# A change to a kernel

A Trainium2 kernel in Tile for eight cores. Each change is traced through the code before it is run; then its result is given, and at the end why.

## The inputs

From the reference program:

~~~python
D_MODEL = 1024
BATCH = 1
SEQ = 2048
DEPTH = 1
GDN_HEAD_DIM = 128
GDN_WIDTH = D_MODEL // 2
GDN_HEADS = GDN_WIDTH // GDN_HEAD_DIM
GDN_CONV = 4
CHUNK = 64
SC_WIDTH = D_MODEL - GDN_WIDTH
SC_GROUPS = 8
SC_CONV = 3
MIX_WIDTH = GDN_WIDTH + SC_WIDTH
IN_COLS = 4 * GDN_WIDTH + 2 * GDN_HEADS + 3 * SC_WIDTH
N_MEM = 256
XATTN_HEADS = 4
XATTN_HEAD_DIM = D_MODEL // XATTN_HEADS
D_FF = ((8 * D_MODEL + 3 * 256 - 1) // (3 * 256)) * 256
EPS = 1e-6
kernel_name = "hybrid_gdn_shortconv_memxattn_block"
_drawn_inputs = setup_float32
def setup_float32(seed: int = 0) -> dict:
    key = jax.random.key(0)
    ks = jax.random.split(key, 24)
    f32 = jnp.float32
    L = DEPTH
    def dense(k, fan_in, shape):
        return jax.random.normal(k, shape, f32) * (fan_in ** -0.5)
    def gain(k, n):
        return 1.0 + 0.02 * jax.random.normal(k, (L, n), f32)
    dt = jnp.exp(jax.random.uniform(ks[5], (L, GDN_HEADS), f32, np.log(1e-3), np.log(1e-1)))
    return {
        "x": jax.random.normal(ks[0], (BATCH, SEQ, D_MODEL), f32),
        "mem": jax.random.normal(ks[1], (BATCH, N_MEM, D_MODEL), f32),
        "norm_mix_g": gain(ks[2], D_MODEL),
        "w_in": dense(ks[3], D_MODEL, (L, D_MODEL, IN_COLS)),
        "conv_qkv_w": dense(ks[4], GDN_CONV, (L, GDN_CONV, 3 * GDN_WIDTH)),
        "a_log": jnp.log(jax.random.uniform(ks[6], (L, GDN_HEADS), f32, 1.0, 16.0)),
        "dt_bias": dt + jnp.log(-jnp.expm1(-dt)),
        "gdn_norm_g": gain(ks[7], GDN_HEAD_DIM),
        "conv_sc_w": dense(ks[8], SC_CONV, (L, SC_CONV, SC_WIDTH)),
        "sc_norm_g": gain(ks[9], SC_WIDTH),
        "w_out": dense(ks[10], MIX_WIDTH, (L, MIX_WIDTH, D_MODEL)),
        "norm_x_g": gain(ks[11], D_MODEL),
        "norm_mem_g": gain(ks[12], D_MODEL),
        "w_xq": dense(ks[13], D_MODEL, (L, D_MODEL, D_MODEL)),
        "w_xk": dense(ks[14], D_MODEL, (L, D_MODEL, D_MODEL)),
        "w_xv": dense(ks[15], D_MODEL, (L, D_MODEL, D_MODEL)),
        "w_xo": dense(ks[16], D_MODEL, (L, D_MODEL, D_MODEL)),
        "norm_ffn_g": gain(ks[17], D_MODEL),
        "w_gate": dense(ks[18], D_MODEL, (L, D_MODEL, D_FF)),
        "w_up": dense(ks[19], D_MODEL, (L, D_MODEL, D_FF)),
        "w_down": dense(ks[20], D_FF, (L, D_FF, D_MODEL)),
        "norm_final_g": 1.0 + 0.02 * jax.random.normal(ks[21], (D_MODEL,), f32),
    }
def setup_float32(seed=0):
    import zlib
    import numpy as np
    out = dict(_drawn_inputs(seed))
    spreads = {}
    factors = {'gdn_norm_g': 7.845,
     'sc_norm_g': 4.825,
     'norm_x_g': 8.0,
     'norm_mem_g': 8.0,
     'norm_ffn_g': 4.748,
     'norm_final_g': 2.747}
    for name, (base, spread) in spreads.items():
        noise = np.random.default_rng([zlib.crc32(name.encode()), seed]).standard_normal(out[name].shape)
        drawn = base * np.exp(spread * noise) if base else spread * noise
        out[name] = __import__('jax').numpy.asarray(drawn.astype(out[name].dtype))
    for name, factor in factors.items():
        out[name] = (out[name] * factor).astype(out[name].dtype)
    return out
def setup_inputs():
    return {k: jnp.asarray(v).astype(jnp.bfloat16) for k, v in setup_float32(0).items()}
~~~

## The kernel

This version passes the check below. Parts that the changes do not touch are left out, as marked.

~~~python
import numpy as np
import ml_dtypes
import concourse.bass as bass
import concourse.tile as tile
from concourse import mybir
from concourse.libnrt import PhysicalAddress, get_dma_mask_from_physical, logical_to_physical_core_id
BF = mybir.dt.bfloat16
F32 = mybir.dt.float32
HF = mybir.dt.float16
AF = mybir.ActivationFunctionType
OP = mybir.AluOpType
AX = mybir.AxisListType
GROUPS = [list(range(8))]
EPS = 1e-6
LEVELS = (2, 4, 8, 16, 32, 64)
def input_shard_spec():
    ab = ("core_a", "core_b")
    return {
        "mem": (None, "hbm", None),
        "w_xq": (None, None, ab),
        "w_xk": (None, None, ab),
        "w_xv": (None, None, ab),
        "w_xo": (None, ab, None),
    }
def _constants():
# ... lines 26 to 28 left out
    c["htab"] = np.tile(np.array([[0.0] + [1.0] * 7]), (128, 1))
# ... lines 30 to 33 left out
    def blk(bs):
        b = i // bs
        return (b[:, None] // 2 == b[None, :] // 2) & (b[:, None] % 2 == 1) & (b[None, :] % 2 == 0)
# ... lines 37 to 47 left out
def kernel(tc, ins, outs):
    nc = tc.nc
    PE, ACT, DVE, POOL, SP = nc.tensor, nc.scalar, nc.vector, nc.gpsimd, nc.sync
    out = outs[0]
    pid = nc.partition_id()
    SIG_SET, LOG_SET, SILU_SET = "sigmoid_and_others", "natural_log_exp_and_others", "silu_and_others"
    TABLED = (AF.Exp, AF.Ln, AF.Sigmoid, AF.Silu)
    phase = {"load": None, "uses": []}
    def order(later, earlier):
        tc.add_manual_dep(later.ins, earlier.ins.name,
                          mybir.DependencyInfo(mybir.DependencyClass.NoSync, mybir.DependencyReason.DATA),
                          reason="table order")
    def act_phase(name):
        load = ACT.preload_act_table_set(name)
        for u in phase["uses"]:
            order(load, u)
        if phase["load"] is not None:
            order(load, phase["load"])
        phase["load"], phase["uses"] = load, []
    def act(o, i, f, **kw):
        r = ACT.activation(out=o, in_=i, func=f, **kw)
        if f in TABLED:
            order(r, phase["load"])
            phase["uses"].append(r)
        return r
    def mm(o, l, r, start, stop):
        return PE.matmul(o, l, r, start=start, stop=stop, skip_group_check=True)
    def tt(o, a, b, op, eng=None):
        return (eng or DVE).tensor_tensor(out=o, in0=a, in1=b, op=op)
    def stt(o, a, s, b, op0, op1, **kw):
        return DVE.scalar_tensor_tensor(out=o, in0=a, scalar=s, in1=b, op0=op0, op1=op1, **kw)
    def ts(o, a, s1, op0, s2=None, op1=None, eng=None):
        kw = {} if op1 is None else {"op1": op1}
        return (eng or DVE).tensor_scalar(out=o, in0=a, scalar1=s1, scalar2=s2, op0=op0, **kw)
    from contextlib import ExitStack
    with ExitStack() as es:
        es.enter_context(tc.manual_schedule(engines={mybir.EngineType.PE}))
        P = es.enter_context(tc.sbuf_pool(name="persist", bufs=1))
        WIN = es.enter_context(tc.sbuf_pool(name="win", bufs=6))
        PS = es.enter_context(tc.psum_pool(name="ps", bufs=1))
        def pst(name="mm", bufs=4, shape=(128, 512), dt=F32):
            return PS.tile(list(shape), dt, name=name, tag=name, bufs=bufs)
        early_pool = tc.sbuf_pool(name="early", bufs=1)
        E_ = early_pool.__enter__()
        scratch = P.tile([128, 16384], HF, name="scratch", tag="AB", bufs=1)
        def carve(o, n):
            return scratch[:, o:o + n]
        x = ins["x"]
        xt = P.tile([128, 2, 1024], BF, name="xt")
        xh = E_.tile([3, 1024], BF, name="xh", tag="blk", bufs=2)[:]
# ... lines 98 to 105 left out
        ctile = P.tile([128, call.shape[1]], BF, name="ctile")
# ... lines 107 to 112 left out
        rowsa = E_.tile([56, 128], BF, name="rowsa")
        rowsb = E_.tile([41, 128], BF, name="rowsb")
        pos = {}
        def row_load(tile_, base, r0, nm, n, eng):
            src = ins[nm]
            flat = src[0, :] if len(src.shape) == 2 else src[0, :, :].flatten()
            eng.dma_start(out=tile_[r0:r0 + n, :], in_=flat.rearrange("(r p) -> r p", p=128))
            pos[nm] = base + r0
# ... lines 121 to 124 left out
        def load_win(c0, eng=SP):
            t = WIN.tile([128, 8, 512], BF, name="win")
            for k2 in range(2):
                eng.dma_start(out=t[:, 4 * k2:4 * k2 + 4, :], in_=winv[:, 4 * k2:4 * k2 + 4, c0:c0 + 512])
            return t
        wab = E_.tile([128, 8, 8], BF, name="wab")
# ... lines 131 to 133 left out
        memt = E_.tile([128, 1024], BF, name="memt")
        SP.dma_start(out=memt[:], in_=ins["mem"][0, :, :])
        wqk = WIN.tile([128, 8, 512], BF, name="win")
        wvo = WIN.tile([128, 8, 512], BF, name="win")
        for nm, dst, c0 in (("w_xk", wqk, 256), ("w_xq", wqk, 0), ("w_xv", wvo, 0)):
            SP.dma_start(out=dst[:, :, c0:c0 + 256], in_=ins[nm][0, :, :].rearrange("(k p) n -> p k n", p=128))
        wo = E_.tile([128, 2, 1024], BF, name="wo")
        SP.dma_start(out=wo[:], in_=ins["w_xo"][0, :, :].rearrange("(k p) n -> p k n", p=128))
        wz, wc, wh, wb = [load_win(c0) for c0 in (1536, 2568, 3080, 2056)]
        adt = E_.tile([128, 8], BF, name="adt")
# ... lines 144 to 152 left out
        ones = P.tile([128, 128], BF, name="ones")
        DVE.memset(ones[:], 1.0)
        idh = P.tile([128, 128], HF, name="idh")
        DVE.tensor_copy(idh[:], identb)
        ident = idh[:]
        nident = P.tile([128, 128], HF, name="nident")
        triu = E_.tile([128, 128], F32, name="triu")
        onesf = E_.tile([128, 128], F32, name="onesf")
        POOL.memset(onesf[:], 1.0)
        ts(nident[:], ident, -1.0, OP.mult, eng=POOL)
        YN = []
# ... lines 164 to 171 left out
        mhalf = P.tile([128, 1], F32, name="mhalf")
        DVE.memset(mhalf[:], -0.5)
        epst = P.tile([128, 1], F32, name="epst")
        DVE.memset(epst[:], EPS)
        eps = epst[:, 0:1]
        onet = P.tile([128, 1], F32, name="onet")
# ... lines 178 to 182 left out
        vecs = P.tile([128, 97], F32, name="vecs")
        def vec(nm, j):
            return vecs[:, pos[nm] + j:pos[nm] + j + 1]
        sm = lambda n, w, dt=F32: P.tile([128, w], dt, name=n)
        junk = P.tile([128, 1024], BF, name="junk")
        junk2 = carve(13312, 1024)
        def sum_squares(src, n, name, parts=128, eng=None):
            ss = P.tile([parts, 1], F32, name="ss_" + name)
            if eng is DVE:
                stt(junk2[0:parts, 0:n], src, 1.0, src, OP.mult, OP.mult, accum_out=ss[:])
            else:
                act(junk[0:parts, 0:n], src, AF.Square, accum_out=ss[:])
            return ss
        def rstd_of(ss, n, name, parts=128):
            v = P.tile([parts, 1], F32, name="v_" + name)
            ts(v[:], ss, 1.0 / n, OP.mult, EPS, OP.add, eng=POOL)
            r = P.tile([parts, 1], F32, name="r_" + name)
            tt(r[:], v[:], mhalf[0:parts, :], OP.pow, POOL)
            return r
        def rstd_log(ss, n, name):
            l = P.tile([128, 1], F32, name="l_" + name)
            act(l[:], ss, AF.Ln, scale=1.0 / n, bias=eps)
            r = P.tile([128, 1], F32, name="r_" + name)
            act(r[:], l[:], AF.Exp, scale=-0.5)
            return r
        kdg = carve(14336, 1024).rearrange("p (m t) -> p m t", m=8)
        xnT = E_.tile([128, 8, 260], HF, name="xnT")
# ... lines 210 to 216 left out
        ss3 = E_.tile([128, 3], F32, name="ss3")
        DVE.memset(ss3[:], 1.0)
        hmask = E_.tile([128, 1], F32, name="hmask")
# ... lines 220 to 230 left out
        l3 = E_.tile([128, 3], F32, name="l3")
        act(l3[:, 0:2], ss3[:, 0:2], AF.Ln, scale=1.0 / 1024, bias=eps)
        act(l3[:, 2:3], ss3[:, 2:3], AF.Ln, scale=1.0 / 1024, bias=nb1[:, 0:1])
        r3 = E_.tile([128, 3], F32, name="r3")
        act(r3[:], l3[:], AF.Exp, scale=-0.5)
        dg = []
        for t in range(2):
            d = P.tile([128, 128], HF, name="dg%d" % t)
            ts(d[:], ident, r3[:, 2 * t:2 * t + 1], OP.mult)
            dg.append(d)
        dgh = E_.tile([3, 3], HF, name="dgh")
        stt(dgh[:], ident[0:3, 0:3], r3[0:3, 1:2], hmask[0:3, 0:1].to_broadcast([3, 3]), OP.mult, OP.mult)
        for k in range(8):
# ... lines 244 to 248 left out
            if k % 2:
                act(xnT[:, k, 0:259], pt[:, 0:259], AF.Copy, scale=g)
            else:
                ts(xnT[:, k, 0:259], pt[:, 0:259], g, OP.mult)
        pab = pst("gd", 4)
# ... lines 254 to 258 left out
        ab = E_.tile([128, 2, 8], F32, name="ab")
# ... lines 260 to 262 left out
        nabs = E_.tile([128, 2, 8], F32, name="nabs")
        stt(nabs[:], ab[:], -1.0, ab[:], OP.mult, OP.min)
        e1 = E_.tile([128, 2, 8], F32, name="e1")
        act(e1[:], nabs[:], AF.Exp)
        l1 = E_.tile([128, 2, 8], F32, name="l1")
# ... lines 268 to 271 left out
        sp_ = E_.tile([128, 2, 4], F32, name="sp_")
        stt(sp_[:], ab[:, :, 0:4], 0.0, l1[:, :, 0:4], OP.max, OP.add)
        lnb = E_.tile([128, 2, 4], F32, name="lnb")
        stt(lnb[:], ab[:, :, 4:8], 0.0, l1[:, :, 4:8], OP.min, OP.subtract)
        gneg = E_.tile([128, 2, 4], F32, name="gneg")
# ... lines 277 to 279 left out
        qk = E_.tile([128, 4, 2, 2, 128], HF, name="qk")
        vT = E_.tile([128, 4, 2, 128], HF, name="vT")
        def project_steps(win, m, c0=0, n=259):
            ps = pst("mm", 4)
            for k in range(8):
                mm(ps[:, 0:n], win[:, k, m * 128:(m + 1) * 128], xnT[:, k, c0:c0 + n], k == 0, k == 7)
                if k % 2 and k < 7:
                    yield
            return ps
        def drain(gen):
            while True:
                try:
                    next(gen)
                except StopIteration as e:
                    return e.value
        def project(win, m, dst, c0=0, n=259):
            ps = drain(project_steps(win, m, c0, n))
            if dst is not None:
                act(dst, ps[:, 0:n], AF.Copy)
            return ps
        def conv_start(win, m, wbase, ps=None):
            src = E_.tile([128, 260], F32, name="prt", bufs=4)
            if ps is None:
                ps = project(win, m, None)
            act(src[:, 0:259], ps[:, 0:259], AF.Copy)
            acc = E_.tile([128, 256], F32, name="acc", bufs=8)
            act(acc[:], ps[:, 0:256], AF.Copy, scale=vec("conv_qkv_w", wbase + m))
            return src, acc, wbase + m
        def conv_taps(st, taps=(1, 2, 3)):
            src, acc, j = st
            for tap in taps:
                stt(acc[:], src[:, tap:tap + 256], vec("conv_qkv_w", tap * 12 + j), acc[:], OP.mult, OP.add)
        def conv_sum(ps, j):
            prods = [E_.tile([128, 260], HF, name="kprt", bufs=2) if tap > 1 else E_.tile([128, 256], F32, name="acc", bufs=8)
                     for tap in range(4)]
            acc = prods[0]
            def step(i):
                tap = (0, 2, 1, 3)[i]
                act(prods[tap][:, 0:256], ps[:, tap:tap + 256], AF.Copy, scale=vec("conv_qkv_w", tap * 12 + j))
                if i == 1:
                    tt(acc[:], acc[:], prods[2][:, 0:256], OP.add, POOL)
                if i == 3:
                    tt(prods[1][:], prods[1][:], prods[3][:, 0:256], OP.add, POOL)
                    tt(acc[:], acc[:], prods[1][:], OP.add, POOL)
            for i in range(4):
                later(i // 2, partial(step, i))
            return None, acc, j
        def conv_finish(st, dst, sqs=None, eng=POOL):
            acc = st[1]
            sg = E_.tile([128, 256], F32, name="sgm", bufs=3)
            act(sg[:], acc[:], AF.Sigmoid)
            a3 = acc[:].rearrange("p (c t) -> p c t", c=2)
            s3 = sg[:].rearrange("p (c t) -> p c t", c=2)
            tt(dst, s3, a3, OP.mult, eng)
            if sqs is not None:
                sq = E_.tile([128, 2, 128], BF, name="sq", bufs=4)
                tt(sq[:], dst, dst, OP.mult, eng)
                sqs.append(sq)
        def square_sums(sqs):
            pss = pst("gd", 4)
            for m, sq in enumerate(sqs):
                for c in range(2):
                    mm(pss[:, c * 4 + m:c * 4 + m + 1], sq[:, c, :], ones[:, 0:1], True, True)
            return pss
        def split_rows(src, n, name):
            rsp = E_.tile([128, 2, n], HF, name="rsp" + name)
            ts(rsp[:, 0, :], src, 0.25, OP.mult)
            stt(rsp[:, 1, :], src, 0.25, rsp[:, 0, :], OP.mult, OP.subtract)
            return rsp
        def rows_of(rsp, n, name):
            p = pst("gd", 4, (128, 512), HF)
            PE.transpose(p[0:2 * n, 0:128], rsp[:].rearrange("p a b -> p (a b)"), ident)
            return p
        def rows_copy(p, n, name):
            RT = E_.tile([2 * n, 128], HF, name="RT" + name)
            DVE.tensor_copy(RT[:], p[0:2 * n, 0:128])
            return RT
        sqk = []
        def k_project(m):
            kprt = E_.tile([128, 260], HF, name="kprt", bufs=2)
            project(wk, m, kprt[:, 0:259])
            return kprt
        def k_conv(m, kprt):
            pc = pst("mm", 4)
            for tap in range(4):
                mm(pc[:, 0:256], kdg[:, 4 * (m - 2) + tap, :], kprt[:, tap:tap + 256], tap == 0, tap == 3)
            sg = E_.tile([128, 256], F32, name="sgm", bufs=3)
            act(sg[:], pc[:, 0:256], AF.Sigmoid)
            dst = qk[:, m, :, 0, :]
            tt(dst, pc[:, 0:256].rearrange("p (c t) -> p c t", c=2), sg[:].rearrange("p (c t) -> p c t", c=2), OP.mult)
            sq = E_.tile([128, 2, 128], BF, name="sq", bufs=4)
            tt(sq[:], dst, dst, OP.mult)
            sqk.append(sq)
        k0 = conv_start(wk, 0, 4)
# ... lines 374 to 394 left out
        from collections import deque
        from functools import partial
        fillers = deque()
        bc4 = lambda a: a.unsqueeze(2).to_broadcast([128, 4, 128])
        b4 = lambda a: a.unsqueeze(1).to_broadcast([128, 4, 128])
        r4 = lambda a: a.rearrange("p (h j) -> p h j", h=4)
        paced, pending, clock, manual = deque(), [], [0], [True]
        def later(n, fn):
            if manual[0]:
                pending.append((clock[0] + n, fn))
            else:
                fn()
        def pace(fn, first=False):
            if manual[0]:
                (paced.appendleft if first else paced.append)(fn)
            else:
                fn()
        def run_due():
            while True:
                due = [e for e in pending if e[0] <= clock[0]]
                if not due:
                    return
                pending.remove(due[0])
                due[0][1]()
        def fill(n):
            i = 0
            while n > 0 and fillers:
                if next(fillers[0], 0) == 0:
                    fillers.popleft()
                n -= 1
                clock[0] += 1
                if i in (0, 2) and paced:
                    paced.popleft()()
                i += 1
                run_due()
        def pace_conv(st, dst, sqs=None):
            def step(tap):
                conv_taps(st, (tap,))
                if tap == 3:
                    later(2, lambda: conv_finish(st, dst, sqs))
            for tap in range(1, 4):
                pace(partial(step, tap))
        def flush():
            while paced:
                paced.popleft()()
            clock[0] += 1000
            run_due()
            manual[0] = False
        sqq = []
        def v_piece(m):
            ps = yield from project_steps(wv, m)
            if m < 2:
                st = conv_start(wv, m, 8, ps)
                pace_conv(st, vT[:, m])
            else:
                st = conv_sum(ps, 8 + m)
                later(13, lambda: conv_finish(st, vT[:, m]))
        zg = E_.tile([128, 4, 256], HF, name="zg")
        def z_piece(m):
            ps = yield from project_steps(wz, m, 3, 256)
            zc = E_.tile([128, 260], F32, name="prt", bufs=4)
            act(zc[:, 0:256], ps[:, 0:256], AF.Copy)
            th = E_.tile([128, 256], F32, name="sgm", bufs=3)
            def last():
                act(th[:], th[:], AF.Exp, scale=-1.0)
                tt(zg[:, m, :], zc[:, 0:256], th[:], OP.mult, POOL)
            later(1, lambda: ts(th[:], zc[:, 0:256], -60.0, OP.max))
            later(2, lambda: act(th[:], th[:], AF.Exp, scale=-1.0))
            later(3, lambda: act(th[:], th[:], AF.Ln, bias=onet[:, 0:1]))
            later(4, last)
        mixT = P.tile([128, 8, 256], HF, name="mixT")
        sc = {}
        def c_piece(m):
            ps = yield from project_steps(wc, m)
            sc["c"] = E_.tile([128, 260], F32, name="prt", bufs=4)
            act(sc["c"][:, 0:259], ps[:, 0:259], AF.Copy)
        def h_piece(m):
            ps = yield from project_steps(wh, m)
            ch = E_.tile([128, 260], F32, name="ch", bufs=2)
            hb = E_.tile([128, 260], F32, name="prt", bufs=4)
            act(hb[:, 0:259], ps[:, 0:259], AF.Copy)
            tt(ch[:, 0:259], hb[:, 0:259], sc["c"][:, 0:259], OP.mult, POOL)
            acc = E_.tile([128, 256], F32, name="sacc", tag="acc", bufs=8)
            sc[m] = acc
            def tap_ops(tap):
                stt(acc[:], ch[:, 1 + tap:257 + tap], vec("conv_sc_w", tap * 4 + m), acc[:], OP.mult, OP.add)
            def first():
                act(acc[:], ch[:, 1:257], AF.Copy, scale=vec("conv_sc_w", m))
                for tap in range(1, 3):
                    later(tap, partial(tap_ops, tap))
            later(6, first)
        def b_piece(m):
            ps = yield from project_steps(wb, m, 3, 256)
            y = E_.tile([128, 256], HF, name="y", bufs=4)
            ysq = E_.tile([128, 256], BF, name="ysq", bufs=4)
            if m == 3:
                def last():
                    tt(y[:], ps[:, 0:256], sc[m][:], OP.mult)
                    act(ysq[:], y[:], AF.Square)
                later(6, last)
            else:
                bc = E_.tile([128, 256], F32, name="sgm", bufs=3)
                act(bc[:], ps[:, 0:256], AF.Copy)
                def prod():
                    tt(y[:], bc[:], sc[m][:], OP.mult, POOL)
                    tt(ysq[:], y[:], y[:], OP.mult, POOL)
                later(1 if m < 2 else 5, prod)
            sc["y", m] = (y, ysq)
        def y_norm(m):
            y, ysq = sc["y", m]
            pn = pst("gd", 4)
            mm(pn[:, 0:256], C["g64"], ysq[:], True, True)
            yl = E_.tile([128, 256], F32, name="yl", tag="acc", bufs=8)
            yr = E_.tile([128, 256], HF, name="yr", bufs=2)
            def scaled():
                with tc.high_priority():
                    stt(mixT[:, 4 + m, :], y[:], vec("sc_norm_g", m), yr[:], OP.mult, OP.mult)
            later(1, lambda: act(yl[:], pn[:, 0:256], AF.Ln, scale=1.0 / 64, bias=eps))
            later(2, lambda: act(yr[:], yl[:], AF.Exp, scale=-0.5))
            later(4, scaled)
        memT = E_.tile([128, 8, 128], HF, name="memT")
        KT = E_.tile([128, 2, 128], HF, name="KT")
        VT = E_.tile([128, 2, 128], HF, name="VT")
        WqT = E_.tile([128, 2, 8, 128], BF, name="WqT")
        absend = E_.tile([128, 2048], HF, name="absend")
        g16 = sm("g16", 8)
        def mem_transpose():
            ts(g16[:], vecs[:, pos["norm_x_g"]:pos["norm_x_g"] + 8], 1.0 / 16, OP.mult)
            for k4 in range(2):
                pt = pst("mm", 4)
                for k in range(4):
                    kk = 4 * k4 + k
                    mm(pt[:, k * 128:(k + 1) * 128], memt[:, kk * 128:(kk + 1) * 128], dgm[:], True, True)
                j = pos["norm_mem_g"] + 4 * k4
                tt(memT[:, 4 * k4:4 * k4 + 4, :], r4(pt[:]), bc4(vecs[:, j:j + 4]), OP.mult)
        def mem_kv(dst, src, c0):
            ps = pst("mm", 4)
            for d in range(2):
                for k in range(8):
                    mm(ps[:, d * 128:(d + 1) * 128], src[:, k, c0 + d * 128:c0 + (d + 1) * 128], memT[:, k, :], k == 0, k == 7)
                    if k % 4 == 3 and (d, k) != (1, 7):
                        yield
            act(dst[:], ps[:, 0:256].rearrange("p (d m) -> p d m", d=2), AF.Copy)
        def mem_wq(d):
            if True:
                for k4 in range(2):
                    pt = pst("mm", 4, (128, 512), BF)
                    for k in range(4):
                        PE.transpose(pt[:, k * 128:(k + 1) * 128], wqk[:, 4 * k4 + k, d * 128:(d + 1) * 128], identb)
                    act(WqT[:, d, 4 * k4:4 * k4 + 4, :], r4(pt[:]), AF.Copy)
        def mem_a():
            for k4 in range(2):
                ps = pst("mm", 4)
                for k in range(4):
                    for d in range(2):
                        mm(ps[:, k * 128:(k + 1) * 128], WqT[:, d, 4 * k4 + k, :], KT[:, d, :], d == 0, d == 1)
                    if k == 1:
                        yield
                pace(partial(tt, absend[:, k4 * 512:(k4 + 1) * 512].rearrange("p (k m) -> p k m", k=4), r4(ps[:]),
                             bc4(g16[:, 4 * k4:4 * k4 + 4]), OP.mult), True)
                if k4 == 0:
                    yield
        def mem_b():
            for n in range(2):
                ps = pst("mm", 4)
                for d in range(2):
                    mm(ps[:], VT[:, d, :], wo[:, d, n * 512:(n + 1) * 512], d == 0, d == 1)
                    if d == 0:
                        yield
                act(absend[:, 1024 + n * 512:1024 + (n + 1) * 512], ps[:], AF.Copy)
                if n == 0:
                    yield
        def norm_steps(m):
            y_norm(m)
            return
            yield
        zs = [z_piece(m) for m in range(4)]
        vs = [v_piece(m) for m in range(1, 4)]
        fillers.extend([vs[0], vs[1], mem_kv(KT, wqk, 256), mem_kv(VT, wvo, 0), vs[2], mem_a(), mem_b()])
        cs_, hs_, bs_ = [[f(m) for m in range(4)] for f in (c_piece, h_piece, b_piece)]
        fillers.extend([cs_[0], hs_[0], cs_[1], hs_[1], bs_[0], bs_[1], zs[0], zs[1], norm_steps(0), cs_[2], hs_[2], bs_[2],
                        zs[2], norm_steps(1), zs[3], norm_steps(2), cs_[3], hs_[3], bs_[3]])
        last_tabled = vs[-1]
        act_phase(LOG_SET)
        pq0 = project(wq, 0, None)
# ... lines 580 to 587 left out
        R = E_.tile([128, 16], F32, name="R")
# ... lines 589 to 593 left out
        es4 = E_.tile([128, 4, 8], F32, name="es4")
# ... lines 595 to 603 left out
        RT = rows_copy(prow, 8, "k")
# ... lines 605 to 613 left out
        for c in range(2):
# ... lines 615 to 618 left out
            E = E_.tile([128, 4, 128], HF, name="E", bufs=2)
# ... lines 620 to 622 left out
        sc4 = E_.tile([128, 4, 8], F32, name="sc4")
# ... lines 624 to 633 left out
        dgm = E_.tile([128, 128], HF, name="dgm")
        ts(dgm[:], ident, rmem[:, 0:1], OP.mult)
        v0 = conv_start(wv, 0, 8)
        for c in range(2):
            pu = pst("gd", 4)
            for h in range(4):
                mm(pu[:, h * 128:(h + 1) * 128], T[c][:, h, :], ident, True, False)
                mm(pu[:, h * 128:(h + 1) * 128], ident, ident, False, True)
            act(U[c][:], r4(pu[:]), AF.Copy)
            mem_wq(c)
        for c in range(2):
# ... lines 645 to 652 left out
        def token_side(c, j, src, slot, dst):
            p = pst("mm" if len(j) > 1 else "gd", 4, (128, 512), HF)
            for h in range(4):
                PE.transpose(p[:, h * 128:(h + 1) * 128], src(h), ident)
            if len(j) > 1:
                if c:
                    pace(partial(tt, dst[1], r4(p[:]), bc4(j[1]), OP.mult), True)
                pace(partial(tt, dst[0], r4(p[:]), bc4(j[0]), OP.mult), True)
                if c:
                    pass
                else:
                    for h in range(4):
                        later(4 + h // 2, partial(act, dst[1][:, h, :], p[:, h * 128:(h + 1) * 128], AF.Copy,
                                                  scale=j[1][:, h:h + 1]))
                return
            for i, (s_, d) in enumerate(zip(j, dst)):
                if i == 0 or c:
                    tt(d, r4(p[:]), bc4(s_), OP.mult)
                else:
                    for h in range(4):
                        act(d[:, h, :], p[:, h * 128:(h + 1) * 128], AF.Copy, scale=s_[:, h:h + 1])
        rhs = [carve(6144 + 1024 * c, 1024).rearrange("p (h j) -> p h j", h=4) for c in range(2)]
        KD = [carve(11264 + 512 * c, 512).rearrange("p (h j) -> p h j", h=4) for c in range(2)]
        QD = [E_.tile([128, 4, 128], HF, name="qd%d" % c) for c in range(2)]
        WU = [E_.tile([128, 4, 256], HF, name="wu%d" % c) for c in range(2)]
        for bs in LEVELS:
# ... lines 679 to 681 left out
            with tc.high_priority():
# ... lines 683 to 695 left out
                for c in range(2):
# ... lines 697 to 700 left out
                    if bs > 2:
                        tr = act(T[c][:].rearrange("p h (n s b) -> p h n s b", s=2, b=half)[:, :, :, 0, :],
                            pt[:, c * 256:(c + 1) * 256].rearrange("p (h n b) -> p h n b", h=4, b=half), AF.Copy)
                        if bs == 64:
                            phase["uses"].append(tr)
            fill(4 if bs < 16 else 3)
            with tc.high_priority():
                for c in range(2):
# ... lines 709 to 713 left out
                    tt(us, pu[:, 0:256].rearrange("p (h n b) -> p h n b", h=4, b=bs), us, OP.add)
            fill(4 if bs < 16 else 3)
            if bs == 64:
                while last_tabled in fillers:
                    fill(1)
                assert not paced and vs[-1] not in fillers
                act_phase(LOG_SET)
                hp = tc.high_priority()
                hp.__enter__()
                pssq = square_sums(sqq)
                lssq = sm("lssq", 8)
                act(lssq[:], pssq[:, 0:8], AF.Ln, bias=eps)
                hp.__exit__(None, None, None)
            if bs == 16:
                for c in range(2):
                    token_side(c, (sc4[:, 0, 4 * c:4 * c + 4], sc4[:, 1, 4 * c:4 * c + 4]),
                               lambda h: qk[:, h, c, 0, :], None, (rhs[c][:, :, 0:128], KD[c][:]))
        hp = tc.high_priority()
        hp.__enter__()
        for c in range(2):
            token_side(c, (sc4[:, 2, 4 * c:4 * c + 4],), lambda h: vT[:, h, c, :], None, (rhs[c][:, :, 128:256],))
        hp.__exit__(None, None, None)
        fill(4)
        hp = tc.high_priority()
        hp.__enter__()
        for c in range(2):
            for hh in range(2):
# ... lines 741 to 745 left out
                if hh:
                    act(WU[c][:, 2 * hh:2 * hh + 2, :], src, AF.Copy)
                else:
                    DVE.tensor_copy(WU[c][:, 2 * hh:2 * hh + 2, :], src)
            if c == 0:
                fill(2)
        hp.__exit__(None, None, None)
        hp = tc.high_priority()
        hp.__enter__()
        M1 = E_.tile([128, 4, 128], HF, name="M1")
        B1 = E_.tile([128, 4, 128], HF, name="B1")
        M2T = E_.tile([128, 4, 128], HF, name="M2T")
        for hh in range(2):
# ... lines 759 to 762 left out
            for h2 in range(2):
                h = 2 * hh + h2
                stt(M1[:, h, :], ident, sc4[:, 3, h:h + 1], pm[:, h2 * 256:h2 * 256 + 128], OP.mult, OP.subtract)
            act(B1[:, 2 * hh:2 * hh + 2, :], pm[:].rearrange("p (h e) -> p h e", h=2)[:, :, 128:256], AF.Copy)
        pm2 = pst("gd", 4)
        for h in range(4):
# ... lines 769 to 773 left out
        ts(lrq[:], lssq[:], -0.5, OP.mult, float(-0.5 * np.log(128.0)), OP.add)
        rho = sm("rho", 8)
        tt(rho[:], lrq[:], lamc, OP.add)
        erho = sm("erho", 8)
        act(erho[:], rho[:], AF.Exp)
        rspq = split_rows(rho[:], 8, "q")
        fill(5)
        hp = tc.high_priority()
        hp.__enter__()
        send = carve(12288, 1024).rearrange("p (h j) -> p h j", h=4)
        pmt, pbt = pst("gd", 4), pst("gd", 4)
        for h in range(4):
            sl = slice(h * 128, (h + 1) * 128)
            mm(pmt[:, sl], M1[:, h, :], M2T[:, h, :], True, True)
            mm(pbt[:, sl], M2T[:, h, :], B1[:, h, :], True, False)
            mm(pbt[:, sl], KD[1][:, h, :], WU[1][:, h, 128:256], False, True)
        act(send[:, :, 0:128], r4(pmt[:]), AF.Copy)
        DVE.tensor_copy(send[:, :, 128:256], r4(pbt[:]))
        hp.__exit__(None, None, None)
        flush()
        region.close()
        recv = E_.tile([128, 8, 1024], HF, name="recv")
        with tc.collective(replica_groups=GROUPS, shared_outs=[recv[:]], sems=1) as cc:
            (rs_,) = cc.sems
            cc.remote_dma_broadcast_einops(recv[:], send[:].rearrange("p h e -> p (h e)"), remote_sem=rs_,
                                           repeat="R p f -> S p R f")
            cc.wait_inc(rs_, 16, acquire=[recv[:]])
        fill(6)
        AB = P.tile([128, 2, 8, 1024], HF, name="AB", tag="AB")
        for half in range(2):
            with tc.collective(replica_groups=GROUPS, shared_outs=[AB[:, half]], sems=1) as cc:
                (rs2,) = cc.sems
                cc.remote_dma_broadcast_einops(AB[:, half], absend[:, half * 1024:(half + 1) * 1024], remote_sem=rs2,
                                               repeat="R p f -> S p R f")
# ... lines 808 to 811 left out
        with tc.high_priority():
# ... lines 813 to 815 left out
            for c in (1, 0):
                pkq[c] = pst("gd", 4)
                for h in range(4):
                    mm(pkq[c][:, h * 128:(h + 1) * 128], qk[:, h, c, 0, :], qk[:, h, c, 1, :], True, True)
        fill(2)
        AT_ = {}
        for c in (1, 0):
            with tc.high_priority():
# ... lines 824 to 827 left out
                ET = E_.tile([128, 4, 128], HF, name="E", bufs=2)
                at = E_.tile([128, 4, 128], HF, name="at%d" % c)
# ... lines 830 to 832 left out
            AT_[c] = at
            fill(4)
        PT = E_.tile([128, 4, 2, 128], HF, name="PT")
        P2 = E_.tile([128, 4, 128], HF, name="P2")
        for c in (1, 0):
            with tc.high_priority():
                pp = pst("gd", 4)
                for h in range(4):
                    sl = slice(h * 128, (h + 1) * 128)
                    mm(pp[:, sl], WU[c][:, h, 0:128], AT_[c][:, h, :], True, False)
                    mm(pp[:, sl], QD[c][:, h, :], nident[:], False, True)
                act(P2[:] if c else PT[:, :, 0, :], r4(pp[:]), AF.Copy, scale=-1.0)
        fill(4)
        with tc.high_priority():
            pp = pst("gd", 4)
            for h in range(4):
                mm(pp[:, h * 128:(h + 1) * 128], M1[:, h, :], P2[:, h, :], True, True)
            act(PT[:, :, 1, :], r4(pp[:]), AF.Copy)
        Sh = E_.tile([128, 8, 4, 128], HF, name="Sh")
        rv = recv[:].rearrange("p r (h e) -> p r h e", h=4)
        POOL.memset(Sh[:, 0], 0.0)
        POOL.tensor_copy(Sh[:, 1], rv[:, 0, :, 128:256])
        for r in range(1, 7):
            for hh in range(2):
                ps = pst("gd", 4)
                hs = slice(2 * hh, 2 * hh + 2)
                for h2 in range(2):
                    h = 2 * hh + h2
                    mm(ps[:, h2 * 128:(h2 + 1) * 128], rv[:, r, h, 0:128],
                       rv[:, 0, h, 128:256] if r == 1 else Sh[:, r, h, :], True, True)
                with tc.high_priority():
                    tt(Sh[:, r + 1, hs], ps[:, 0:256].rearrange("p (h e) -> p h e", h=2), rv[:, r, hs, 128:256], OP.add)
                fill(2)
        while cs_[3] in fillers and fillers[0] is not cs_[3]:
            fill(1)
        wov = ins["w_out"][0, :, :].rearrange("(k p) n -> p k n", p=128)
        wout = []
        for n in range(2):
            t = WIN.tile([128, 8, 512], BF, name="win")
# ... lines 872 to 874 left out
        def wout_part(t, n, ks):
            if (t, n) not in pwo:
                pwo[t, n] = pst("mm", 4)
            for k in ks:
                mm(pwo[t, n][:], mixT[:, k, t * 128:(t + 1) * 128], wout[n][:, k, :], k == 4, k == 7)
        Sin = E_.tile([128, 4, 128], HF, name="Sin")
        with tc.high_priority():
            DVE.tensor_copy(Sin[:].rearrange("p h e -> p (h e)").unsqueeze(1),
                            Sh[:].rearrange("p r h e -> p r (h e)")[:, bass.ds(pid, 1), :])
        def wout_all(ks, ts_=(0, 1)):
            for t in ts_:
                for n in range(2):
                    wout_part(t, n, ks)
        fill(2)
        osqs, ozs = [], []
        for hh in range(2):
# ... lines 891 to 897 left out
                mm(po[:, h2 * 256:(h2 + 1) * 256], Sin[:, h, :], PT[:, h].rearrange("p c t -> p (c t)"), False, h2 == 1)
            osq = E_.tile([128, 512], BF, name="osq", bufs=2)
            act(osq[:], po[:], AF.Square)
            oz = E_.tile([128, 512], HF, name="oz", bufs=2)
            tt(oz[:], po[:], zg[:, 2 * hh:2 * hh + 2, :].rearrange("p h t -> p (h t)"), OP.mult)
            osqs.append(osq); ozs.append(oz)
        wout_all((4,))
        fill(4)
        for hh in range(2):
            pn = pst("gd", 4)
            mm(pn[:], ones[:], osqs[hh][:], True, True)
            ol = E_.tile([128, 512], F32, name="ol", tag="blk", bufs=2)
            r = act(ol[:], pn[:], AF.Ln, scale=1.0 / 128, bias=eps)
            if hh:
                order(r, norm_exp)
            orr = E_.tile([128, 512], HF, name="orr", bufs=2)
            norm_exp = act(orr[:], ol[:], AF.Exp, scale=-0.5)
            stt(mixT[:, 2 * hh:2 * hh + 2, :].rearrange("p h t -> p (h t)"), ozs[hh][:], vec("gdn_norm_g", 0), orr[:],
                OP.mult, OP.mult)
            if hh == 0:
                wout_all((5,), (0,))
        fill(99)
        wout_all((5,), (1,))
        wout_all((6,))
        y_norm(3)
        wout_all((0, 1))
        early_pool.__exit__(None, None, None)
        L = es.enter_context(tc.sbuf_pool(name="late", bufs=1, reuse_waits="tile"))
        FW = es.enter_context(tc.sbuf_pool(name="ffw", bufs=14, reuse_waits="tile"))
        wg = ins["w_gate"][0, :, :].rearrange("(k p) n -> p k n", p=128)
# ... lines 928 to 930 left out
        for f in range(11):
            pair = []
            for src in (wg, wu_):
                t = FW.tile([128, 8, 256], BF, name="fw")
# ... lines 935 to 938 left out
        for f in range(11):
            t = FW.tile([128, 2, 1024], BF, name="fw")
            SP.dma_start(out=t[:], in_=wd[:, 2 * f:2 * f + 2, :])
            wds.append(t)
        gfin = L.tile([128, 1024], BF, name="gfin")
        SP.dma_start(out=gfin[:], in_=ins["norm_final_g"][:].unsqueeze(0).to_broadcast([128, 1024]))
        h1 = L.tile([128, 2, 1024], HF, name="h1")
        h2 = L.tile([128, 2, 1024], HF, name="h2")
        hT = L.tile([128, 8, 256], HF, name="hT")
        pr = L.tile([128, 2, 4, 256], HF, name="pr")
        prT = L.tile([128, 8, 256], HF, name="prT")
        fT = L.tile([128, 8, 256], HF, name="fT")
        rx = [None, None]
        drec = [None, None]
        cp = [0]
        def evac(dst, src):
            cp[0] += 1
            if cp[0] % 2:
                DVE.tensor_copy(dst, src)
            else:
                act(dst, src, AF.Copy)
        def h1_part(t, n):
            nsl = slice(n * 512, (n + 1) * 512)
            wout_part(t, n, (2, 3, 7))
            tt(h1[:, t, nsl], pwo[t, n][:], xt[:, t, nsl], OP.add)
        def h1_stats(t):
            rx[t] = rstd_log(sum_squares(h1[:, t, :], 1024, "h1%d" % t)[:], 1024, "h1%d" % t)
        def h1_transpose(t):
            for k4 in range(2):
                pt = pst("gd", 4, (128, 512), HF)
                for k in range(4):
                    kk = 4 * k4 + k
                    PE.transpose(pt[:, k * 128:(k + 1) * 128], h1[:, t, kk * 128:(kk + 1) * 128], ident)
                evac(hT[:, 4 * k4:4 * k4 + 4, t * 128:(t + 1) * 128], r4(pt[:]))
        smx = []
        for t in range(2):
            smx.append([L.tile([128, 4], F32, name="%s%d" % (n, t)) for n in ("rmax", "nb_", "sums", "rec")])
            drec[t] = L.tile([128, 4, 128], HF, name="drec%d" % t)
# ... lines 977 to 992 left out
        def probs_transpose(t, n):
            if True:
                pt = pst("gd", 4)
                for j in range(4):
                    r = 4 * n + j
                    mm(pt[:, j * 128:(j + 1) * 128], pr[:, t, r // 2, (r % 2) * 128:(r % 2) * 128 + 128],
                       drec[t][:, r // 2, :], True, True)
                evac(prT[:, 4 * n:4 * n + 4, t * 128:(t + 1) * 128], r4(pt[:]))
        ssh2 = [sm("ssh2%d" % t, 2) for t in range(2)]
        def attend(t, n):
            nsl = slice(n * 512, (n + 1) * 512)
            ps = pst("mm", 4)
            for r in range(8):
                mm(ps[:], prT[:, r, t * 128:(t + 1) * 128], AB[:, 1, r, n * 512:(n + 1) * 512], r == 0, r == 7)
            tt(h2[:, t, nsl], ps[:], h1[:, t, nsl], OP.add)
            act(junk[:, nsl], h2[:, t, nsl], AF.Square, accum_out=ssh2[t][:, n:n + 1])
        rh2 = [None, None]
        def h2_rstd(t):
            nb2, l2, r2 = sm("nb2%d" % t, 1), sm("l2%d" % t, 1), sm("r2%d" % t, 1)
            if t:
                ts(nb2[:], ssh2[t][:, 0:1], 1.0 / 1024, OP.mult, EPS, OP.add, eng=POOL)
                ts(l2[:], ssh2[t][:, 1:2], 1.0 / 1024, OP.mult, nb2[:, 0:1], OP.add, eng=POOL)
                tt(r2[:], l2[:], mhalf[:], OP.pow, POOL)
                rh2[t] = r2
            else:
                ts(nb2[:], ssh2[t][:, 0:1], 1.0 / 1024, OP.mult, EPS, OP.add)
                act(l2[:], ssh2[t][:, 1:2], AF.Ln, scale=1.0 / 1024, bias=nb2[:, 0:1])
                act(r2[:], l2[:], AF.Exp, scale=-0.5)
                rh2[t] = r2
        def h2_norm(t):
            rf = rh2[t]
            dgf = L.tile([128, 128], HF, name="dgf", bufs=2)
            ts(dgf[:], ident, rf[:, 0:1], OP.mult)
            for k4 in range(2):
                pt = pst("gd", 4)
                for k in range(4):
                    kk = 4 * k4 + k
                    mm(pt[:, k * 128:(k + 1) * 128], h2[:, t, kk * 128:(kk + 1) * 128], dgf[:], True, True)
                j = pos["norm_ffn_g"] + 4 * k4
                tt(fT[:, 4 * k4:4 * k4 + 4, t * 128:(t + 1) * 128], r4(pt[:]), bc4(vecs[:, j:j + 4]), OP.mult)
# ... lines 1033 to 1056 left out
        hff = L.tile([128, 22, 256], BF, name="hff")
        def gate_up(f, c0, n):
            ps = pst("mm", 4)
            for gu in range(2):
                wt = fws[f // 2][gu]
                for k in range(8):
                    mm(ps[:, gu * n:(gu + 1) * n], wt[:, k, (f % 2) * 128:(f % 2) * 128 + 128], fT[:, k, c0:c0 + n], k == 0, k == 7)
            sg = L.tile([128, 256], BF, name="sg", bufs=3)
            act(sg[:, 0:n], ps[:, 0:n], AF.Silu)
            tt(hff[:, f, c0:c0 + n], ps[:, n:2 * n], sg[:, 0:n], OP.mult)
# ... lines 1067 to 1075 left out
        every = P.tile([128, 2, 8, 1024], BF, name="every", tag="AB", bufs=1)
# ... lines 1077 to 1080 left out
        fg = L.tile([128, 2, 1024], HF, name="fg")
        ob = L.tile([128, 2, 1024], BF, name="ob")
        yd = L.tile([128, 8, 128], HF, name="yd")
        class Chunk:
            def __init__(self, t, pr, npieces):
                self.t, self.pr, self.name = t, pr, "%d_%d" % (t, pr.start)
                self.ssp = sm("ssp" + self.name, 3)
                self.i, self.bias = 0, None
                w = 1024 // npieces
                self.pieces = [slice(i * w, (i + 1) * w) for i in range(npieces)]
            def columns(self, pd, c0, n):
                t, pr, nsl = self.t, self.pr, slice(c0, c0 + n)
                fin = L.tile([128, 512], HF, name="fin", bufs=4)
                tt(fin[pr, 0:n], pd[pr, 0:n], h2[pr, t, nsl], OP.add)
                sq = self.ssp[pr, self.i:self.i + 1]
                act(junk[pr, nsl], fin[pr, 0:n], AF.Square, accum_out=sq)
                if c0 + n < 1024:
                    nb = sm("bias%s%d" % (self.name, self.i), 1)
                    ts(nb[pr], sq, 1.0 / 1024, OP.mult, epst[pr, 0:1] if self.bias is None else self.bias, OP.add)
                    self.bias = nb[pr, 0:1]
                tt(fg[pr, t, nsl], fin[pr, 0:n], gfin[pr, nsl], OP.mult)
                self.i += 1
# ... lines 1103 to 1144 left out
                def to_rows(ch, d0, d1):
                    pt = pst("gd", 4)
                    for j in range(d1 - d0):
                        mm(pt[0:ch.pr.stop, j * 128:(j + 1) * 128], yd[:, d0 + j, 0:ch.pr.stop], ident, True, True)
                    ch.columns(pt, d0 * 128, (d1 - d0) * 128)
                    if d1 == 8:
                        ch.send()
# ... lines 1152 to 1163 left out
~~~

## The check

Each version is built for the chip and then run in the instruction-level simulator with its race detector on. The run must end, and the outputs must be finite and agree with the reference within bounds. A version can fail by a data race, a semaphore race, a deadlock, NaN or inf, wrong values, a read of memory that it has not written, or a refusal by the build. The simulator fills memory that was never written with NaN and refuses most reads of bytes that still belong to an earlier tile. Tile gives a tile its slot at its first write; tiles of one tag take their slots in the order in which the code first writes them, while other ready work may be reordered; a deadlock over slots is found when the kernel is built.

## Change 1, to the kernel above

~~~diff
--- before.py
+++ after.py
@@ -322,7 +322,7 @@
                     tt(prods[1][:], prods[1][:], prods[3][:, 0:256], OP.add, POOL)
                     tt(acc[:], acc[:], prods[1][:], OP.add, POOL)
             for i in range(4):
-                later(i // 2, partial(step, i))
+                later(1 + i, partial(step, i))
             return None, acc, j
         def conv_finish(st, dst, sqs=None, eng=POOL):
             acc = st[1]
@@ -570,7 +570,7 @@
             yield
         zs = [z_piece(m) for m in range(4)]
         vs = [v_piece(m) for m in range(1, 4)]
-        fillers.extend([vs[0], vs[1], mem_kv(KT, wqk, 256), mem_kv(VT, wvo, 0), vs[2], mem_a(), mem_b()])
+        fillers.extend([vs[0], vs[1], mem_kv(KT, wqk, 256), vs[2], mem_kv(VT, wvo, 0), mem_a(), mem_b()])
         cs_, hs_, bs_ = [[f(m) for m in range(4)] for f in (c_piece, h_piece, b_piece)]
         fillers.extend([cs_[0], hs_[0], cs_[1], hs_[1], bs_[0], bs_[1], zs[0], zs[1], norm_steps(0), cs_[2], hs_[2], bs_[2],
                         zs[2], norm_steps(1), zs[3], norm_steps(2), cs_[3], hs_[3], bs_[3]])
@@ -662,7 +662,7 @@
                     pass
                 else:
                     for h in range(4):
-                        later(4 + h // 2, partial(act, dst[1][:, h, :], p[:, h * 128:(h + 1) * 128], AF.Copy,
+                        later(2 + h // 2, partial(act, dst[1][:, h, :], p[:, h * 128:(h + 1) * 128], AF.Copy,
                                                   scale=j[1][:, h:h + 1]))
                 return
             for i, (s_, d) in enumerate(zip(j, dst)):
@@ -725,7 +725,7 @@
                 act(lssq[:], pssq[:, 0:8], AF.Ln, bias=eps)
                 hp.__exit__(None, None, None)
             if bs == 16:
-                for c in range(2):
+                for c in (1, 0):
                     token_side(c, (sc4[:, 0, 4 * c:4 * c + 4], sc4[:, 1, 4 * c:4 * c + 4]),
                                lambda h: qk[:, h, c, 0, :], None, (rhs[c][:, :, 0:128], KD[c][:]))
         hp = tc.high_priority()
@@ -777,7 +777,7 @@
         erho = sm("erho", 8)
         act(erho[:], rho[:], AF.Exp)
         rspq = split_rows(rho[:], 8, "q")
-        fill(5)
+        fill(3)
         hp = tc.high_priority()
         hp.__enter__()
         send = carve(12288, 1024).rearrange("p (h j) -> p h j", h=4)
@@ -798,7 +798,7 @@
             cc.remote_dma_broadcast_einops(recv[:], send[:].rearrange("p h e -> p (h e)"), remote_sem=rs_,
                                            repeat="R p f -> S p R f")
             cc.wait_inc(rs_, 16, acquire=[recv[:]])
-        fill(6)
+        fill(8)
         AB = P.tile([128, 2, 8, 1024], HF, name="AB", tag="AB")
         for half in range(2):
             with tc.collective(replica_groups=GROUPS, shared_outs=[AB[:, half]], sems=1) as cc:
@@ -862,7 +862,7 @@
                        rv[:, 0, h, 128:256] if r == 1 else Sh[:, r, h, :], True, True)
                 with tc.high_priority():
                     tt(Sh[:, r + 1, hs], ps[:, 0:256].rearrange("p (h e) -> p h e", h=2), rv[:, r, hs, 128:256], OP.add)
-                fill(2)
+                fill(2 if r == 1 else 1)
         while cs_[3] in fillers and fillers[0] is not cs_[3]:
             fill(1)
         wov = ins["w_out"][0, :, :].rearrange("(k p) n -> p k n", p=128)
~~~

### Trace

1. The diff, hunk by hunk.
 - `conv_sum`: the four product steps move from clock +0, +0, +1, +1 to +1, +2, +3, +4. They touch tags `kprt` and `acc` and a PSUM tile of tag `mm`.
 - `fillers.extend`: `vs[2]` moves ahead of `mem_kv(VT, ...)`.
 - `token_side`: the ACT copies into `KD[0]` move from +4, +5 to +2, +3.
 - bs == 16: chunk order becomes (1, 0). Touches two `mm` tiles, `rhs` and `KD`.
 - `fill(5)` becomes `fill(3)` before the send, and `fill(6)` becomes `fill(8)` after it.
 - The prefix loop over r: `fill(2)` becomes `fill(2 if r == 1 else 1)`.

2. The fillers have to be counted. `project_steps` yields at k = 1, 3, 5 and then returns, so a projection piece takes 4 steps. `mem_kv` yields at (0,3), (0,7), (1,3), so it takes 4. `mem_a` and `mem_b` have 3 yields each, so 4 each. `norm_steps` takes 1. In the new order: v1 1–4, v2 5–8, KT 9–12, v3 13–16, VT 17–20, mem_a 21–24, mem_b 25–28, c0 29–32, h0 33–36, c1 37–40, h1 41–44, b0 45–48, b1 49–52, z0 53–56, z1 57–60, norm0 61, c2 62–65, h2 66–69, b2 70–73, z2 74–77, norm1 78, z3 79–82, norm2 83, c3 84–87, h3 88–91, b3 92–95.

3. `conv_sum`. The last `next` of v2 runs at clock 7, so its steps are due at 8, 9, 10, 11 and `conv_finish` at 20. For v3 the last `next` runs at 15: steps at 16 to 19, finish at 28. The tap order 0, 2, 1, 3 is unchanged. Each POOL add is issued after the ACT writes it reads: `prods[2]` is written at i = 1 just before its add, and `prods[1]` and `prods[3]` are written by i = 3. Could `kprt`, with two slots, lock? v2's pair is read by its POOL adds at 9 and 11, which wait for nothing on PE, so v3's first write at 17 gets a slot. Closed.

4. Table phase. Printed fills up to the bs == 64 check are 3 × 8 + 3 × 6 = 42. v3's Sigmoid is issued at 28, before `act_phase(LOG_SET)`. `assert not paced and vs[-1] not in fillers`: v3 leaves the deque at 16, and no hunk changes how many closures `pace` receives or when. Holds on the printed lines.

5. The swapped mem pieces. `mem_a` reads `KT`, finished at step 12. `mem_b` reads `VT`, finished at step 20, and starts at 25. Both writers come earlier in the code.

6. `token_side`. With (1, 0) and `appendleft`, the head of `paced` becomes rhs0, rhs1, KD1; formerly it was rhs1, KD1, rhs0. Both transposes are already written, and the closures bind their own `p` and `dst`. The KD0 copies are due at 32 and 33, after the call at 30. `KD` is read only after the level loop. The values are the same.

7. `flush`. Printed fills give 42 + 4 + 2 + 3 = 51 at the flush, formerly 53. Question: can `flush` leave taps of an `h_piece` pending when `b_piece` then runs its product inline? h1 ends at clock 43, `first` is due at 49, and its taps at 50 and 51. `run_due` at 51 issues the last tap. b1's fourth step comes after the flush and reads `sc[1]`, by then complete. The `fill(8)` returns the count to 59, as 5 + 6 did.

8. After that: `fill(2)` 61, two `fill(4)` 69, `fill(4)` 73. The prefix loop formerly added 6 × 2 × 2 = 24, reaching 97, past 95, so the deque was empty. Now r = 1 adds 4 (77) and r = 2..6 add 5 × 2 × 1 = 10 (87). Step 87 is the last of c3, so `while cs_[3] in fillers and ...` stops at once, with h3 and b3 still queued.

9. What runs next? `fill(2)` takes h3's steps 88 and 89: its `ps` of tag `mm` has received k = 0..3 and is open. Then `wout_all((4,))` calls `wout_part` for four (t, n) pairs, each doing `pwo[t, n] = pst("mm", 4)`. Five `mm` tiles are wanted in four slots. h3's tile is freed only after its k = 4..7 matmuls, written in the later `fill(4)`, and after the ACT copy into `hb`. PE is under `tc.manual_schedule(engines={mybir.EngineType.PE})`, so its instructions keep code order: the fourth `pwo` write stands in front of the matmuls that would free its slot.

10. Does the cycle rest only on that half-open tile? No. b3's `ps` is first written after all four `pwo` tiles. Those are released only after `h1_part`, which runs `wout_part(t, n, (2, 3, 7))` and reads `pwo`. Row 7 of `mixT` is written by `y_norm(3)`, which reads the `ysq` that b3's `last` makes from b3's own `ps`. So b3 waits for a `pwo` slot, and each `pwo` waits for b3. Slot order follows first writes in the code, so reordering other engines does not help. `fill(99)` comes too late.

11. Do weight slots add to it? The last six `win` tiles are wz, wc, wh, wb and two `wout`, with `bufs=6`, so those fit together. Left-out lines, such as 808–811 and 891–897, could hold further fills. Six or more extra steps before `wout_all((4,))` would empty the deque, and the printed lines do not show any.

12. Weighing. The conv, token and flush changes close on the clock counts. The prefix loop's ten missing steps leave h3 and b3 behind the four `pwo` tiles. By the printed count that is a slot cycle on every schedule, expected to be met when the kernel is built. The remaining doubt is a fill in an omitted line. Forecast: a deadlock.

Verdict before the run: it deadlocks (chance of passing: 23 in 100).

### Result

The version deadlocked.

~~~text
concourse.bass_interp.DeadlockException: Deadlock detected!
Tile every_2505 (needed by I-2506, InstMemset from kernel.py::1079) is waiting for a slot of tag 'AB' of pool 'persist' (bufs=1); all of that tag's slots are held by AB_1279.
Tile mm_1581 (needed by I-1582, InstMatmult from kernel.py::74) is waiting for a slot of tag 'mm' (without tag= or offset=, a tile's tag is its name) of pool 'ps' (bufs=4); all of that tag's slots are held by mm_1544, mm_1575, mm_1577, mm_1579.
If the tiles on a line above must be live at the same time, raise bufs= for their tag or give some of them another tag.
Core 0, ins I-1583, InstMatmult from kernel.py::74 deadlocked waiting for instruction I-1582, InstMatmult from kernel.py::74 to start in instruction I-1583
Core 0, ins I-1584, InstMatmult from kernel.py::74 deadlocked waiting for instruction I-1583, InstMatmult from kernel.py::74 to start in instruction I-1584
Core 0, ins I-1589, InstActivation from kernel.py::68 deadlocked waiting for instruction I-1586, InstMatmult from kernel.py::74 to complete in instruction I-1589
Core 0, ins I-1590, InstTensorTensor from kernel.py::76 deadlocked waiting for instruction I-1589, InstActivation from kernel.py::68 to complete in instruction I-1590
Core 0, ins I-1592, InstActivation from kernel.py::68 deadlocked waiting for instruction I-1590, InstTensorTensor from kernel.py::76 to complete in instruction I-1592
Core 0, ins I-1593, InstTensorScalarPtr from kernel.py::78 deadlocked waiting for instruction I-1590, InstTensorTensor from kernel.py::76 to complete in instruction I-1593
Core 0, ins I-1593, InstTensorScalarPtr from kernel.py::78 deadlocked waiting for instruction I-1592, InstActivation from kernel.py::68 to complete in instruction I-1593
Core 0, ins I-1594, InstTensorScalarPtr from kernel.py::78 deadlocked waiting for instru
~~~

## Trying a fix

Steps 8 to 10 found this fault: `mm_1581` is the fourth `pwo`, `mm_1575`, `mm_1577`, `mm_1579` the first three, `mm_1544` h3's half-filled tile; I-1589 is its ACT copy. The shortened prefix loop set it off. The existing `while` must empty `fillers`, keeping that shorter pacing.

~~~diff
--- before.py
+++ after.py
@@ -864,5 +864,5 @@
                     tt(Sh[:, r + 1, hs], ps[:, 0:256].rearrange("p (h e) -> p h e", h=2), rv[:, r, hs, 128:256], OP.add)
                 fill(2 if r == 1 else 1)
-        while cs_[3] in fillers and fillers[0] is not cs_[3]:
+        while fillers:
             fill(1)
         wov = ins["w_out"][0, :, :].rearrange("(k p) n -> p k n", p=128)
~~~

The loop now issues steps 88 to 95, so h3 and b3 are complete before the first `pwo` tile. Their `mm` tiles are released by ACT and DVE reads that need no later matmul, and `AB` is then read and freed. After `flush` their delayed work runs inline, as before the change. The risk is a race or slot fault that the deadlock hid in the moved conv, token or flush work; the clock counts show none, so a pass is expected. Chance of passing: 88 in 100.

The patched version passed the check.

The run confirms that draining `fillers` before the first `pwo` tile ends the deadlock and that no moved hunk then fails in this version; it was not run on a chip. The patch cures the fault. Steps 88 to 95 are no longer spread among the output work, as change 1 placed them: they are issued in a row after the prefix loop, and the later fills find nothing. The shorter fills inside the loop stay. No hunk was tested alone.

## Why change 1 failed

Tiles of tag `mm` take their slots in the order of their first writes, and `tc.manual_schedule(engines={mybir.EngineType.PE})` keeps PE in code order. A half-filled tile whose remaining matmuls stand behind a write that wants its slot, with no other slot of the tag coming free, is therefore never released. Before the change the prefix loop alone carried the count past 95, so no filler was open or queued when `pwo` took all four slots.

The `every` line is a consequence, since the readers of `AB` come later.

On a chip. The build stops while the instructions are being ordered, so no program exists and nothing reaches a chip.

The trace in hindsight. The forecast was right. Steps 8 to 10 decide it and hold: the count of 87, h3 half open after `fill(2)`, and the four `pwo` tiles.

Step 11's doubt is settled: the message shows h3's last matmuls still to come, so the left-out lines hold no fills that would have emptied the deque. Step 10's second cycle, b3 against the four `pwo` tiles, follows from the code but was not run alone. The patched version lacks it too, as b3 is written before any `pwo` tile.

To carry over. When a change thins out filler steps, recount the total up to the first long-lived tiles of the fillers' PSUM tag. A filler still queued there may need a slot that those tiles hold until it finishes. A filler still open there holds a slot that they may want, while its remaining matmuls stand behind their writes.
